# A change to a kernel

A Trainium2 kernel in raw Bass. Each change is traced through the code before it is run; then its result is given, and at the end why.

## The inputs

From the reference program:

~~~python
D_MODEL = 1024
BATCH = 1
SEQ = 512
DEPTH = 2
N_MIXERS = 4
HEAD_DIM = 64
GROUP_WIDTH = D_MODEL // N_MIXERS
GROUP_HEADS = GROUP_WIDTH // HEAD_DIM
DIFF_DIM = HEAD_DIM // 2
ROPE_THETA = 10000.0
Q_BLOCK = 128
GDN_CHUNK = 64
CONV_K = 4
D_FF = ((8 * D_MODEL // 3 + 255) // 256) * 256
RWKV_DECAY_LORA = 64
RWKV_A_LORA = 64
RWKV_V_LORA = 32
RWKV_G_LORA = 160
N_MOD = 9
EPS = 1e-6
LNX_EPS = 64e-5
SPLIT_SIZES = (
    3 * GROUP_WIDTH,
    3 * GROUP_WIDTH,
    3 * GROUP_WIDTH,
    GROUP_HEADS, GROUP_HEADS, GROUP_WIDTH,
    GROUP_WIDTH, GROUP_WIDTH, GROUP_WIDTH,
    RWKV_DECAY_LORA, RWKV_A_LORA, RWKV_G_LORA,
)
RWKV_START = 9 * GROUP_WIDTH + 2 * GROUP_HEADS + GROUP_WIDTH
kernel_name = "hybrid_parallel_heads_diff_stick_gdn_rwkv7_macaron_adaln"
~~~

The reference program's inputs, by name, type and shape:

~~~text
x: float32 [1, 512, 1024]
c: float32 [1, 1024]
ada_w: float32 [2, 1024, 9216]
ada_b: float32 [2, 9216]
norm_g: float32 [2, 3, 1024]
ffn_w13: float32 [2, 2, 1024, 5632]
ffn_w2: float32 [2, 2, 2816, 1024]
w_in: float32 [2, 1024, 3624]
w_out: float32 [2, 1024, 1024]
diff_qk_g: float32 [2, 2, 32]
diff_lambda: float32 [2, 4, 32]
diff_subln_g: float32 [2, 64]
gdn_conv_w: float32 [2, 4, 768]
gdn_a_log: float32 [2, 4]
gdn_dt_bias: float32 [2, 4]
gdn_norm_g: float32 [2, 64]
rwkv_mu: float32 [2, 1056]
rwkv_w0: float32 [2, 256]
rwkv_w_up: float32 [2, 64, 256]
rwkv_a0: float32 [2, 256]
rwkv_a_up: float32 [2, 64, 256]
rwkv_g_up: float32 [2, 160, 256]
rwkv_k_k: float32 [2, 256]
rwkv_k_a: float32 [2, 256]
rwkv_r_k: float32 [2, 4, 64]
rwkv_lnx_w: float32 [2, 256]
rwkv_lnx_b: float32 [2, 256]
rwkv_vmix_down: float32 [1, 1024, 32]
rwkv_vmix_mu: float32 [1, 32]
rwkv_v0: float32 [1, 256]
rwkv_vmix_up: float32 [1, 32, 256]
~~~

## The kernel

This version passes the check below. Parts that the changes do not touch are left out, as marked.

~~~python
from contextlib import ExitStack
import math
import numpy as np
import concourse.bass as bass
from concourse import mybir
F32 = mybir.dt.float32
ALU = mybir.AluOpType
ACT = mybir.ActivationFunctionType
AX = mybir.AxisListType
D, S, L = 1024, 512, 2
P = 128
KT = D // P
F = ((8 * D // 3 + 255) // 256) * 256
FT = F // P
# ... lines 15 to 20 left out
FH = FT // 2
ADA = 9 * D // 256
ADA_FIRST = 2 * D // 256
# ... lines 24 to 37 left out
for _name, _n in [("ident", 128), ("ones", 128), ("group32", 128), ("group64", 128), ("rot", 128),
# ... lines 39 to 41 left out
                  ("sel_beta", 256), ("sel_head", 512), ("reset", 512), ("eps", 1), ("lnx_eps", 1), ("one", 1)]:
# ... lines 43 to 62 left out
def constants():
# ... lines 64 to 69 left out
    put("ones", np.ones((P, P)))
# ... lines 71 to 85 left out
    put("neg_ones", -np.ones((P, P)))
# ... lines 87 to 99 left out
    put("eps", np.full((P, 1), EPS))
    put("lnx_eps", np.full((P, 1), LNX_EPS))
    put("one", np.ones((P, 1)))
# ... lines 103 to 107 left out
def trunk(nc, x_t, cond, params, lora, consts, rope_t, w_ada_start, w_ada_next, w_ada, w_13, w_2, w_proj, w_out, out_t):
    with ExitStack() as ctx:
# ... lines 110 to 122 left out
        h = sb("h", P, KT, S)
        xn = sb("xn", P, KT, S)
        x_lo = sb("x_lo", P, KT, S, dt=F32R, over=address["xn"])
        area = sb("area", P, 54, S)
        area_r = sb("area_r", P, 54, S, dt=F32R, over=address["area"])
        x_hi = area_r[:, X_HI:X_HI + KT, :]
        cst = sb("cst", P, NCONST)
        par = sb("par", P, NPARAM)
        rs = sb("rs", P, S)
        acc = sb("acc", P, 2, 256)
        condc = sb("condc", P, KT)
        mod = sb("mod", P, 72)
# ... lines 135 to 147 left out
        def sem(name):
            for a, b in (("ffn1_", "ffn_"), ("ffn2_", "ffn_"), ("mix_", "proj_"), ("dq_", "r_")):
                name = name.replace(a, b)
            if name not in signals:
                signals[name] = ctx.enter_context(nc.semaphore(name))
            return signals[name]
        def const(name, n=128, at=0, rows=P):
            a = CONSTS[name] + at
            return cst[0:rows, a:a + n]
# ... lines 157 to 159 left out
        def unit(u, a=0, b=S, r0=0, r1=P):
            return area[r0:r1, u, a:b]
        def units(u, n, k, w):
            return area[:, u:u + n, :].rearrange("p u s -> p (u s)").rearrange("p (k w) -> p k w", w=w)
        def bank(b, a=0, e=512, r0=0, r1=P):
            return ps[r0:r1, b, a:e]
# ... lines 166 to 178 left out
        class Weights:
# ... lines 180 to 194 left out
                eng.wait_ge(loaded[n % RING], 16 * (n // RING + 1))
                return ring[:, n % RING, 0:stream[n][1]]
            def high(self, act, stage, i, used, count):
                w = self.arrived(act, stage, "w", i)
                if i >= 2:
                    act.wait_ge(sem(used), count)
                act.activation(w_hi[:, i % 2, 0:w.shape[1]], w, ACT.Copy).then_inc(sem(f"{stage}_hi"), 1)
            def low(self, dve, stage, i):
                n = self.place(stage, "w", i)
                cols = stream[n][1]
                dve.wait_ge(sem(f"{stage}_hi"), i + 1)
                dve.tensor_tensor(w_lo[:, i % 2, 0:cols], ring[:, n % RING, 0:cols],
                                  w_hi[:, i % 2, 0:cols].bitcast(F32), ALU.subtract).then_inc(sem(f"{stage}_lo"), 1)
            def take(self, pe, stage, i):
                pe.wait_ge(sem(f"{stage}_lo"), i + 1)
                return w_hi[:, i % 2, :], w_lo[:, i % 2, :]
        def ada_signals(stage):
            return [f"{stage}_part", f"{stage}_acc", f"{stage}_ada"]
        def ada_sum(dve, stage, i, w=None):
            if w is None:
                w = weights.arrived(dve, stage, "a", i)
            if i >= 2:
                dve.wait_ge(sem(f"{stage}_ada"), i - 1)
            for k in range(KT):
                if k:
                    dve.wait_ge(sem(f"{stage}_part"), (KT - 1) * i + k)
                    ins = dve.scalar_tensor_tensor(out=acc[:, i % 2, :], in0=w[:, k * 256:k * 256 + 256],
                                                   scalar=condc[:, k:k + 1], in1=acc[:, i % 2, :],
                                                   op0=ALU.mult, op1=ALU.add)
                else:
                    ins = dve.tensor_scalar(acc[:, i % 2, :], w[:, 0:256], condc[:, 0:1], None, ALU.mult)
                ins.then_inc(sem(f"{stage}_part" if k < KT - 1 else f"{stage}_acc"), 1)
        def ada_columns(pe, stage, i, b, j):
            pe.wait_ge(sem(f"{stage}_acc"), i + 1)
            for e in range(2):
# ... lines 230 to 235 stand in the diff
            for k, ((wh, wl), (xh, xl)) in enumerate(terms):
                if ready:
                    pe.wait_ge(sem(ready), k // tiles + 1)
                for a, b in ((wh, xh), (wh, xl), (wl, xh)):
                    mm = pe.matmul(out, a, b, start=(i == 0), stop=(i == n - 1))
                    i += 1
            return mm
        order = []
        weights = Weights()
        previous = []
        def zero_previous(block, names):
            old = list(previous)
            previous.clear()
            previous.extend(names)
            for n in names:
                sem(n)
            @block.gpsimd
            def _(pool):
# ... lines 254 to 286 stand in the diff
        def modulation_dve(dve):
            link = in_order(dve, sem("mod_dve"))
            dve.wait_ge(sem("par_in"), 16)
            dl = prm("dlam", 0, 128).rearrange("p (a b d) -> p a b d", a=2, b=2)
            link(dve.tensor_tensor(lamt[:, 0:64].rearrange("p (a d) -> p a d", a=2),
                                   dl[:, :, 0, :], dl[:, :, 1, :], ALU.mult))
            link(dve.tensor_reduce(lamt[:, 64:66], lamt[:, 0:64].rearrange("p (a d) -> p a d", a=2),
                                   AX.X, ALU.add))
            link(dve.tensor_tensor(mod[:, 0:16], bank(4, 0, 16), prm("ada_b", 0, 16), ALU.add))
            norm_factor(dve, 0)
            dve.tensor_tensor(subg[:, :], prm("subln"), prm("one_minus"), ALU.mult)
            dve.wait_ge(sem("mod_exp"), 1)
            link(dve.tensor_tensor(lam[:, 2:3], lam[:, 0:1], lam[:, 1:2], ALU.subtract))
            link(dve.tensor_tensor(lam[:, 3:4], lam[:, 2:3], prm("lam_init"), ALU.add))
        def norm_factor(dve, n):
# ... lines 302 to 338 stand in the diff
                if k:
                    j = k - 1
                    dve.wait_ge(sem(f"{stage}_xhi"), j + 1)
                    dve.scalar_tensor_tensor(out=x_lo[:, j, :], in0=xn[:, j, :], scalar=mod[:, n * 24 + j:n * 24 + j + 1],
                                             in1=x_hi[:, j, :].bitcast(F32), op0=ALU.add, op1=ALU.subtract)\
                        .then_inc(sem(f"{stage}_xlo"), 1)
        def x_parts(k):
            return x_hi[:, k, :], x_lo[:, k, :]
        def ffn(n, stage, ada):
            n_ada = ADA - ADA_FIRST if ada else ADA_FIRST
            n_w = FT + 2 * KT
            def freed(i):
                return (f"{stage}_gate_up", i + 1) if i < FT else (f"{stage}_down", i - FT + 1)
            def part(w, f):
# ... lines 353 to 359 stand in the diff
                        sp.dma_start(par[:, :], params_l).then_inc(sem("par_in"), 16)
# ... lines 361 to 367 stand in the diff
                        while done < min(upto, n_ada):
                            if ada:
                                ada_columns(pe, stage, done, 4 if done < 4 else 5, 2 * (ADA_FIRST + done))
                            else:
                                ada_columns(pe, stage, done, 4, 2 * done)
                            done += 1
                    for f in range(FT):
                        w = weights.take(pe, stage, f)
                        if f >= 2:
                            pe.wait_ge(sem(f"{stage}_mul"), f - 1)
                        for up in range(2):
                            mm = product(pe, bank(2 * (f % 2) + up),
                                         [(part(w, 2 * k + up), x_parts(k)) for k in range(KT)],
                                         f"{stage}_xlo" if f + up == 0 else None)
                        mm.then_inc(sem(f"{stage}_gate_up"), 1)
                        columns(f)
                    pe.wait_ge(sem(f"{stage}_act_lo"), FT)
                    for i in range(2 * KT):
                        d, second = divmod(i, 2)
                        w = weights.take(pe, stage, FT + i)
                        if d >= 2 and not second:
                            pe.wait_ge(sem(f"{stage}_h"), d - 1)
                        for f in range(FH):
                            g = second * FH + f
                            for c, (a, b) in enumerate(((0, 1), (0, 0), (1, 1))):
                                mm = pe.matmul(bank(6 + d % 2), w[a][:, f * 128:f * 128 + 128], area_r[:, b * FT + g, :],
# ... lines 394 to 399 stand in the diff
                    for f in range(FT):
                        act.wait_ge(sem(f"{stage}_gate_up"), f + 1)
                        act.activation(unit(f), bank(2 * (f % 2)), ACT.Silu).then_inc(sem(f"{stage}_silu"), 1)
# ... lines 403 to 410 stand in the diff
                    def ada_next():
                        nonlocal done
                        if done < n_ada:
                            ada_sum(dve, stage, done)
                            done += 1
                    norm_dve(dve, n, stage)
                    for f in range(FT):
                        dve.wait_ge(sem(f"{stage}_silu"), f + 1)
                        dve.tensor_tensor(unit(f), bank(2 * (f % 2) + 1), unit(f), ALU.mult).then_inc(sem(f"{stage}_mul"), 1)
                        weights.low(dve, stage, f + 2)
                        dve.wait_ge(sem(f"{stage}_act_hi"), f + 1)
                        dve.tensor_tensor(area_r[:, f, :], unit(f), area_r[:, FT + f, :].bitcast(F32), ALU.subtract)\
                            .then_inc(sem(f"{stage}_act_lo"), 1)
                        ada_next()
                    if ada:
                        dve.wait_ge(sem(f"{stage}_ada"), 4)
                        dve.tensor_tensor(mod[:, 16:24], bank(4, 16, 24), prm("ada_b", 16, 8), ALU.add)\
                            .then_inc(sem(f"{stage}_mod"), 1)
                        dve.wait_ge(sem(f"{stage}_mod"), 1)
                        dve.tensor_scalar(half[:, 0:8], mod[:, 16:24], 0.5, None, ALU.mult).then_inc(sem(f"{stage}_mod"), 1)
                        dve.wait_ge(sem(f"{stage}_mod"), 2)
                    for i in range(FT + 2, n_w + 2):
                        if i < n_w:
                            weights.low(dve, stage, i)
                        ada_next()
                        d, second = divmod(i - FT - 2, 2)
                        if second:
                            residual_dve(dve, n, d, (f"{stage}_down", 2 * d + 2), f"{stage}_h")
                    if ada:
                        dve.wait_ge(sem(f"{stage}_ada"), n_ada)
                        dve.tensor_tensor(mod[:, 24:72], bank(5, 24, 72), prm("ada_b", 24, 48), ALU.add)\
                            .then_inc(sem(f"{stage}_mod"), 1)
                        dve.wait_ge(sem(f"{stage}_mod"), 3)
                        norm_factor(dve, 1)
                        norm_factor(dve, 2)
                        dve.tensor_copy(half[:, 8:16], mod[:, 40:48])
                        dve.tensor_scalar(half[:, 16:24], mod[:, 64:72], 0.5, None, ALU.mult)
# ... lines 448 to 452 left out
            for i in tiles_:
                last = dve.tensor_scalar(unit(CONV + i), unit(GDN_IN + i), prm("conv", 18 + i), None, ALU.mult)
            link(last)
            for back in range(1, 4):
                for i in tiles_:
                    last = dve.scalar_tensor_tensor(
                        out=unit(CONV + i, back, S), in0=unit(GDN_IN + i, 0, S - back),
                        scalar=prm("conv", (3 - back) * 6 + i), in1=unit(CONV + i, back, S), op0=ALU.mult, op1=ALU.add)
                    if back == 3:
                        last.then_inc(sem("conv_done"), 1)
                if back < 3:
                    link(last)
        def shift(dve, link, tiles_):
            for i in tiles_:
                r = 64 if i == 8 else P
                y, d = R_ + i, SHIFT + i % 2
                dve.tensor_tensor(unit(d, 1, S, 0, r), unit(y, 0, S - 1, 0, r), unit(y, 1, S, 0, r), ALU.subtract)
                last = dve.tensor_scalar(unit(d, 0, 1, 0, r), unit(y, 0, 1, 0, r), -1.0, None, ALU.mult)
            link(last)
            for i in tiles_:
                r = 64 if i == 8 else P
                y, d = R_ + i, SHIFT + i % 2
                last = dve.scalar_tensor_tensor(out=unit(y, 0, S, 0, r), in0=unit(d, 0, S, 0, r),
                                                scalar=prm("mu", i, 1, 0, r), in1=unit(y, 0, S, 0, r),
                                                op0=ALU.mult, op1=ALU.add)
            link(last)
        def projection():
            n_u = len(W_IN_UNITS)
            with nc.Block(no_gpsimd_drain=True) as block:
                zero_previous(block, norm_signals("proj") + ["proj_hi", "proj_lo", "proj_done", "proj_copied_act",
                                                             "proj_copied_dve", "conv_dve", "conv_done", "conv_silu",
                                                             "shift_dve"])
                @block.sync
                def _(sp):
# ... lines 487 to 493 stand in the diff
                        if u >= 4:
                            pe.wait_ge(sem("proj_copied_dve" if u % 2 else "proj_copied_act"), (u - 4) // 2 + 1)
                        product(pe, bank(u % 4),
                                [(tuple(x[:, k * 256 + u % 2 * 128:k * 256 + u % 2 * 128 + 128] for x in w), x_parts(k))
                                 for k in range(KT)], None if u else "proj_xlo").then_inc(sem("proj_done"), 1)
                @block.scalar
                def _(act):
                    norm_act(act, 1, "proj")
                    for u in range(0, n_u, 2):
                        act.wait_ge(sem("proj_done"), u + 1)
                        act.activation(unit(u), bank(u % 4), ACT.Copy).then_inc(sem("proj_copied_act"), 1)
                        if u // 2 + 2 < n_u // 2:
                            weights.high(act, "proj", u // 2 + 2, "proj_done", u + 2)
                        if GDN_IN + 2 <= u < GDN_IN + 8:
                            for i in (u - GDN_IN - 2, u - GDN_IN - 1):
                                act.wait_ge(sem("conv_done"), i + 1)
                                act.activation(unit(GDN_IN + i), unit(CONV + i), ACT.Silu).then_inc(sem("conv_silu"), 1)
                @block.vector
                def _(dve):
                    conv_link, shift_link = in_order(dve, sem("conv_dve")), in_order(dve, sem("shift_dve"))
                    norm_dve(dve, 1, "proj")
                    for u in range(1, n_u, 2):
                        if u // 2 + 2 < n_u // 2:
                            weights.low(dve, "proj", u // 2 + 2)
                        dve.wait_ge(sem("proj_done"), u + 1)
                        dve.tensor_copy(unit(u), bank(u % 4)).then_inc(sem("proj_copied_dve"), 1)
                        dve.wait_ge(sem("proj_copied_dve"), u // 2 + 1)
                        dve.wait_ge(sem("proj_copied_act"), u // 2 + 1)
                        here = [v for v in (u - 1, u)]
                        if GDN_IN <= u < GDN_IN + 6:
                            convolve(dve, conv_link, [v - GDN_IN for v in here])
                        here = [v - R_ for v in here if v >= R_]
                        if here:
                            shift(dve, shift_link, here)
        def diff_attention():
# ... lines 529 to 531 left out
            scale = 32 ** -0.5
# ... lines 533 to 536 left out
            with nc.Block(no_gpsimd_drain=True) as block:
                zero_previous(block, ["dq_sq", "dq_ss", "dq_ln", "dq_rs", "dq_scaled", "dq_rot", "dq_dve",
# ... lines 539 to 542 left out
                def _(sp):
                    sp.dma_start(area[:, ROPE:ROPE + 2, :], rope_t).then_inc(sem("rope_in"), 16)
                @block.tensor
                def _(pe):
# ... lines 547 to 562 left out
                    def scores(i):
                        hh, q = divmod(i, TT)
# ... lines 565 to 576 left out
                    def turn(i):
                        hh, q = divmod(i, TT)
# ... lines 579 to 585 left out
                    def value(i):
                        hh, q = divmod(i, TT)
# ... lines 588 to 607 left out
                def _(act):
                    for u in range(4):
                        act.wait_ge(sem("dq_ss"), u + 1)
                        act.activation(unit(RS + u), bank(u), ACT.Ln, bias=const("eps", 1), scale=1.0 / 32)\
                            .then_inc(sem("dq_ln"), 1)
                    for u in range(4):
                        act.wait_ge(sem("dq_ln"), u + 1)
                        act.activation(unit(RS + u), unit(RS + u), ACT.Exp, scale=-0.5).then_inc(sem("dq_rs"), 1)
# ... lines 616 to 619 left out
                    for i in range(n_it + 2):
                        if i < n_it:
                            hh, q = divmod(i, TT)
# ... lines 623 to 626 left out
                            for c in range(2):
                                s = 8 * (i % DEPTH) + c
                                act.activation(unit(PR + 2 * (i % DEPTH) + c, 0, n), bank(2 * (i % DEPTH) + c, 0, n), ACT.Exp,
                                               bias=st[:, s + 2:s + 3], scale=scale, accum_out=st[:, s + 4:s + 5])\
# ... lines 631 to 639 left out
                    for p in range(2):
                        act.wait_ge(sem("do_ss"), p + 1)
                        act.activation(unit(RS + p), bank(p), ACT.Ln, bias=const("eps", 1), scale=1.0 / 64)\
                            .then_inc(sem("do_ln"), 1)
                    for p in range(2):
                        act.wait_ge(sem("do_ln"), p + 1)
                        act.activation(unit(RS + p), unit(RS + p), ACT.Exp, scale=-0.5).then_inc(sem("do_rs"), 1)
                @block.vector
                def _(dve):
# ... lines 649 to 667 left out
                    for i in range(n_it + 1):
                        if i < n_it:
# ... lines 670 to 675 left out
                            dve.tensor_scalar(st[:, s + 2:s + 4], st[:, s:s + 2], -scale, None, ALU.mult)\
# ... lines 677 to 689 left out
                        if i in (n_it // 2 + 3, n_it):
                            p = i // n_it
                            dve.wait_ge(sem("d_pv"), n_it // 2 * (p + 1))
                            dve.tensor_copy(xn[:, p, :], bank(7)).then_inc(sem("d_o"), 1)
                            dve.wait_ge(sem("d_o"), 2 * p + 1)
                            dve.tensor_tensor(unit(SQ + p), xn[:, p, :], xn[:, p, :], ALU.mult).then_inc(sem("d_o"), 1)
                    for p in range(2):
                        dve.wait_ge(sem("do_rs"), p + 1)
                        dve.scalar_tensor_tensor(out=xn[:, p, :], in0=xn[:, p, :], scalar=subg[:, 0:1],
                                                 in1=unit(RS + p), op0=ALU.mult, op1=ALU.mult)
        def stick_breaking():
# ... lines 701 to 713 left out
            with nc.Block(no_gpsimd_drain=True) as block:
                zero_previous(block, ["s_q", "sv_t", "sv_nat", "s_z", "s_sp", "s_l0", "s_l", "s_arg", "s_a",
# ... lines 716 to 765 left out
                def _(act):
# ... lines 767 to 771 left out
                    for i in range(NH + 2):
# ... lines 773 to 780 left out
                        if i < NH:
# ... lines 782 to 787 left out
                            for step in range(1, 3):
                                for k in range(N_U):
                                    act.wait_ge(sem("s_sp"), 3 * N_U * i + N_U * (step - 1) + k + 1)
                                    t = whole(TMP, i, k)
                                    if step == 1:
                                        ins = act.activation(t, t, ACT.Exp, scale=-1.0)
                                    else:
                                        ins = act.activation(t, t, ACT.Ln, bias=const("one", 1))
                                    ins.then_inc(sem("s_sp"), 1)
                @block.vector
                def _(dve):
# ... lines 799 to 813 left out
                    for p in range(2):
                        dve.wait_ge(sem("s_pv"), 2 * p + 2)
                        dve.tensor_copy(xn[:, 2 + p, :], bank(6 + p))
        def gdn_prepare():
            SQ, RS, EG, RB, GG, GDIF = FREE, FREE + 4, FREE + 8, FREE + 10, FREE + 11, FREE + 12
            with nc.Block(no_gpsimd_drain=True) as block:
                zero_previous(block, ["g_x", "g_sp", "g_rows", "g_sq", "g_ss", "g_ln", "g_rs",
# ... lines 821 to 825 left out
                def _(sp):
                    sp.dma_start(area[:, LORA_U:LORA_U + 2, :].rearrange("p u s -> p (u s)")[:, 0:NLORA],
                                 of(lora).rearrange("l p n -> (l p) n")).then_inc(sem("lora_in"), 16)
                    sp.wait_ge(sem("lora_in"), 16)
# ... lines 830 to 854 left out
                def _(act):
# ... lines 856 to 860 left out
                    act.activation(gg, gg, ACT.Exp, scale=-1.0).then_inc(sem("g_sp"), 1)
                    act.activation(nea[0:8, :], prm("a_log", 0, 1, 0, 8), ACT.Exp).then_inc(sem("g_sp"), 1)
                    act.wait_ge(sem("g_sp"), 3)
                    act.activation(gg, gg, ACT.Ln, bias=const("one", 1, 0, 8)).then_inc(sem("g_sp"), 1)
# ... lines 865 to 870 left out
                    for u in range(4):
                        act.wait_ge(sem("g_ss"), u + 1)
                        act.activation(unit(RS + u), bank(u), ACT.Ln, bias=const("eps", 1)).then_inc(sem("g_ln"), 1)
                    for u in range(4):
                        act.wait_ge(sem("g_ln"), u + 1)
                        act.activation(unit(RS + u), unit(RS + u), ACT.Exp, scale=-0.5).then_inc(sem("g_rs"), 1)
# ... lines 877 to 919 left out
        def rwkv_prepare():
# ... lines 921 to 923 left out
            with nc.Block(no_gpsimd_drain=True) as block:
                zero_previous(block, ["r_sig", "r_lora", "r_gates", "r_lw", "r_dve", "r_sq", "r_ss",
# ... lines 926 to 962 left out
                def _(act):
# ... lines 964 to 967 left out
                    for u, b, c in ((30, 0, "w0"), (32, 2, "a0"), (34, 6, "v0")):
                        for p in range(2):
                            act.activation(unit(u + p), bank(b + p), ACT.Sigmoid, bias=prm(c, p)).then_inc(sem("r_gates"), 1)
                    for p in range(2):
                        act.activation(unit(R_GATE + p), bank(4 + p), ACT.Copy).then_inc(sem("r_gates"), 1)
                    for p in range(2):
                        act.wait_ge(sem("r_ss"), p + 1)
                        act.activation(unit(44 + p), bank(p), ACT.Ln, bias=const("eps", 1)).then_inc(sem("r_ln"), 1)
                    for p in range(2):
                        act.wait_ge(sem("r_ln"), p + 1)
                        act.activation(unit(44 + p), unit(44 + p), ACT.Exp, scale=-0.5).then_inc(sem("r_rs"), 1)
# ... lines 979 to 981 left out
                    act.activation(two(46), two(34), ACT.Exp, scale=-1.0).then_inc(sem("r_e"), 1)
# ... lines 983 to 1043 left out
        def delta_rules():
# ... lines 1045 to 1081 left out
            with nc.Block(no_gpsimd_drain=True) as block:
                zero_previous(block, ["c_init", "c_decay", "c_dif", "c_exp", "c_mask", "c_mats", "c_evac",
# ... lines 1084 to 1087 left out
                def _(pe):
# ... lines 1089 to 1148 left out
                    def right_sides(t):
                        pe.wait_ge(sem("c_zc"), t + 1)
                        pe.wait_ge(sem("c_xa"), x_sum(t, LEVELS - 1, 1))
                        for i in range(8):
                            mixer, hh = divmod(i, 4)
# ... lines 1154 to 1156 left out
                        for i in range(8):
                            mixer, hh = divmod(i, 4)
# ... lines 1159 to 1172 left out
                    def scan_y(c):
                        t, cp = divmod(c, 2)
# ... lines 1175 to 1179 left out
                        for mp in range(4):
                            mixer, pair = divmod(mp, 2)
# ... lines 1182 to 1193 left out
                        for mp in range(4):
                            mixer, pair = divmod(mp, 2)
# ... lines 1196 to 1219 left out
                def _(act):
                    def copy_y(c):
                        act.wait_ge(sem("c_y"), c + 1)
                        act.activation(xn[:, 4:8, 64 * c:64 * c + 64], b8(5)[:, 0:4, :], ACT.Copy)\
# ... lines 1224 to 1261 left out
                def _(dve):
                    def scan_u(c):
                        t, cp = divmod(c, 2)
# ... lines 1265 to 1300 left out
                            dve.tensor_tensor(nt[:, c:d, :], b4(g)[:, 2:4, :], strict, ALU.mult)
                            dve.tensor_tensor(qt[:, b:c, :], b4(2 + g)[:, 0:2, :], di[:, a:a + 2, :], ALU.mult)
                            dve.tensor_tensor(qt[:, c:d, :], b4(2 + g)[:, 2:4, :], incl, ALU.mult)\
                                .then_inc(sem("c_evac"), 1)
                        dve.wait_ge(sem("c_late"), t + 1)
                        for g in range(2):
                            dve.tensor_tensor(aak[:, 2 * g:2 * g + 2, :], b4(6 + g)[:, 0:2, :], strict, ALU.mult)
                            last = dve.tensor_tensor(qrk[:, 2 * g:2 * g + 2, :], b4(6 + g)[:, 2:4, :], incl, ALU.mult)
                        last.then_inc(sem("c_late_evac"), 1)
                        for s in range(LEVELS):
                            if s == 0:
                                for g in range(2):
                                    dve.wait_ge(sem("c_ns"), 2 * LEVELS * t + g + 1)
                                    dve.tensor_tensor(xt_bd[:, 4 * g:4 * g + 4, :], nss[0][:, 4 * g:4 * g + 4, :],
                                                      ident4, ALU.add).then_inc(sem("c_xa"), 1)
                                for g in range(2):
                                    dve.wait_ge(sem("c_w"), 2 * LEVELS * t + g + 1)
                                    dve.tensor_tensor(x_bd[:, 4 * g:4 * g + 4, :], b4(g), ident4, ALU.add)\
                                        .then_inc(sem("c_xa"), 1)
                                continue
                            if t and s in (1, 3):
                                scan_u(2 * (t - 1) + s // 2)
                            for g in range(2):
                                last = s == LEVELS - 1
                                for xt in ((True,) if last else (False, True)):
                                    dve.wait_ge(sem("c_xp"), x_prod(t, s, g, xt and not last))
                                    a = bd4(xt_bd if xt else x_bd, g)
                                    dve.tensor_tensor(a, a, bank((6 if xt else 2) + g), ALU.add).then_inc(sem("c_xa"), 1)
                            if t and s in (1, 3):
                                scan_t(2 * (t - 1) + s // 2)
                    for c in (2 * TT - 2, 2 * TT - 1):
                        scan_u(c)
                        scan_t(c)
        def mix_out():
# ... lines 1335 to 1341 stand in the diff
                @block.tensor
                def _(pe):
                    for p in range(2):
                        mm = pe.matmul(bank(4 + p), const("group64"), xn[:, 6 + p, :], start=True, stop=True)
                    mm.then_inc(sem("m_mean"), 1)
                    for u in range(4):
                        pe.wait_ge(sem("m_sq"), u + 1)
                        pe.matmul(bank(u), const("group64"), unit(SQ + u), start=True, stop=True).then_inc(sem("m_ss"), 1)
                    for d in range(KT):
                        if d % 2 == 0:
                            w = weights.take(pe, "mix", d // 2)
                        if d >= 2:
                            pe.wait_ge(sem("mix_added"), d - 1)
# ... lines 1355 to 1360 stand in the diff
                        weights.high(act, "mix", i, "", 0)
                    for q in range(2):
                        act.activation(x_hi[:, 2 * q:2 * q + 2, :], xn[:, 2 * q:2 * q + 2, :], ACT.Copy)\
                            .then_inc(sem("m_xhi"), 1)
                    for u in range(4):
                        act.wait_ge(sem("m_ss"), u + 1)
                        act.activation(unit(RS + u), bank(u), ACT.Ln, scale=1.0 / 64,
                                       bias=const("eps" if u < 2 else "lnx_eps", 1)).then_inc(sem("m_ln"), 1)
                    for u in range(4):
                        act.wait_ge(sem("m_ln"), u + 1)
                        act.activation(unit(RS + u), unit(RS + u), ACT.Exp, scale=-0.5).then_inc(sem("m_rs"), 1)
                    for q in (2, 3):
# ... lines 1373 to 1380 stand in the diff
                    def low_part(q):
                        dve.wait_ge(sem("m_xhi"), q + 1)
                        dve.tensor_tensor(x_lo[:, 2 * q:2 * q + 2, :], xn[:, 2 * q:2 * q + 2, :],
                                          x_hi[:, 2 * q:2 * q + 2, :].bitcast(F32), ALU.subtract).then_inc(sem("m_xlo"), 1)
                    for p in range(2):
                        dve.tensor_tensor(unit(SQ + p), xn[:, 4 + p, :], xn[:, 4 + p, :], ALU.mult).then_inc(sem("m_sq"), 1)
                    dve.wait_ge(sem("m_mean"), 1)
                    for p in range(2):
                        dve.scalar_tensor_tensor(out=xn[:, 6 + p, :], in0=bank(4 + p), scalar=-1.0 / 64, in1=xn[:, 6 + p, :],
                                                 op0=ALU.mult, op1=ALU.add).then_inc(sem("m_dev"), 1)
                    dve.wait_ge(sem("m_dev"), 2)
                    for p in range(2):
                        dve.tensor_tensor(unit(SQ + 2 + p), xn[:, 6 + p, :], xn[:, 6 + p, :], ALU.mult).then_inc(sem("m_sq"), 1)
                    for i in range(2):
                        weights.low(dve, "mix", i)
                    for q in range(2):
                        low_part(q)
                    for u in range(4):
                        dve.wait_ge(sem("m_rs"), u + 1)
                        last = dve.scalar_tensor_tensor(out=xn[:, 4 + u, :], in0=xn[:, 4 + u, :],
                                                        scalar=prm("gdn_g") if u < 2 else prm("lnx_w", u - 2),
                                                        in1=unit(RS + u), op0=ALU.mult, op1=ALU.mult)
                    link(last)
                    dve.tensor_tensor(xn[:, 4:6, :], xn[:, 4:6, :], area[:, GATE:GATE + 2, :], ALU.mult)\
                        .then_inc(sem("m_ready"), 1)
                    for p in range(2):
                        last = dve.scalar_tensor_tensor(out=xn[:, 6 + p, :], in0=xn[:, 6 + p, :], scalar=prm("lnx_b", p),
                                                        in1=unit(BONUS + p), op0=ALU.add, op1=ALU.add)
                    link(last)
                    dve.tensor_tensor(xn[:, 6:8, :], xn[:, 6:8, :], area[:, R_GATE:R_GATE + 2, :], ALU.mult)\
                        .then_inc(sem("m_ready"), 1)
# ... lines 1412 to 1419 stand in the diff
            def of(a):
                return a[bass.ds(layer, 1)]
            params_l = of(params).rearrange("l p n -> (l p) n")
            def blocks(stage, kind, array, *index):
                for i in range(array.shape[1 + len(index)]):
                    a = of(array)
                    for x in (*index, i):
                        a = a[:, x]
                    yield (stage, kind), (a.rearrange("l p n -> (l p) n"), array.shape[-1])
            def streamed(blocks_):
                for (stage, kind), block in blocks_:
                    order.append((stage, kind, sum(o[:2] == (stage, kind) for o in order)))
                    stream.append(block)
            def beside(product_blocks, stage, array):
                rest = [((stage, "a"), b) for _, b in blocks("", "", array)]
                return (x for i, b in enumerate(product_blocks) for x in [b, *rest[i - 2:i - 1 if i >= 2 else 0]])
            streamed(beside([*blocks("ffn1", "w", w_13, 0), *blocks("ffn1", "w", w_2, 0)], "ffn1", w_ada))
            streamed(blocks("proj", "w", w_proj))
            streamed(blocks("mix", "w", w_out))
            streamed(beside([*blocks("ffn2", "w", w_13, 1), *blocks("ffn2", "w", w_2, 1)], "ffn2", w_ada_next))
            ffn(0, "ffn1", True)
            projection()
            diff_attention()
            stick_breaking()
            gdn_prepare()
            rwkv_prepare()
            delta_rules()
            mix_out()
            ffn(2, "ffn2", False)
            with nc.Block(no_gpsimd_drain=True) as block:
                zero_previous(block, [])
                @block.vector
                def _(dve):
                    for s in loaded:
                        dve.sem_clear(s)
        with nc.Block() as block:
            @block.sync
            def _(sp):
                sp.dma_start(out_t, h[:, :, :]).then_inc(sem("stored"), 16)
                sp.wait_ge(sem("stored"), 16)
def pack(inputs):
# ... lines 1461 to 1467 left out
    x_t = np.ascontiguousarray(f["x"][0].T.reshape(KT, P, S).transpose(1, 0, 2))
    cond = np.ascontiguousarray(f["c"][0].reshape(KT, P).T)
# ... lines 1470 to 1472 left out
    w13 = f["ffn_w13"].reshape(L, 2, D, 2, FT, P).transpose(0, 1, 2, 4, 3, 5).reshape(L, 2, D, 2 * F)
    w_13 = blocks(w13, 256)
    w_2 = blocks(f["ffn_w2"].reshape(L, 2, 2, F // 2, D), P)
    w_2 = np.ascontiguousarray(w_2.transpose(0, 1, 3, 2, 4, 5).reshape(L, 2, 2 * KT, P, FH * P))
    w_in = np.zeros((L, D, len(W_IN_UNITS) * P), np.float32)
# ... lines 1478 to 1518 left out
    return {"x_t": x_t, "cond": cond, "params": par, "lora": lora, "consts": constants(), "rope_t": rope(),
            "w_ada_start": w_ada_start, "w_ada_next": w_ada_next, "w_ada": w_ada, "w_13": w_13,
            "w_2": w_2, "w_proj": w_proj, "w_out": w_out}
def kernel(**inputs):
# ... lines 1523 to 1527 left out
    out = nc.dram_tensor("out_t", (P, KT, S), F32, kind="ExternalOutput").ap()
# ... lines 1529 to 1531 left out
    return np.ascontiguousarray(got.transpose(1, 0, 2).reshape(D, S).T.reshape(1, S, D))
~~~

## The check

Each version is built for the chip and then run in the instruction-level simulator with its race detector on. The run must end, and the outputs must be finite and agree with the reference within bounds. A version can fail by a data race, a semaphore race, a deadlock, NaN or inf, wrong values, a read of memory that it has not written, or a refusal by the build. The simulator fills memory that was never written with NaN and refuses most reads of bytes that still belong to an earlier tile. The race detector takes semaphore waits and drains, with what follows from them, as order. Queue order serves between TensorE's matmuls and transposes, except in the row-tile case below; on another engine it does not order a compute instruction's write after an earlier compute instruction's read, whatever the distance. It also counts as data races, when nothing orders them, two engines on one PSUM bank and 32-partition quadrant, reads included; two matmuls from different row tiles of one tiling mode into one bank and quadrant; and two Pool instructions in which different Q7 cores both read or both write the same 16 partitions, the cores being counted from each operand's start partition. A wait on an engine's compute instruction covers its earlier compute instructions. Most reads of SBUF or PSUM bytes last written under another tensor's name are refused, padding included.

## Change 1, to the kernel above

~~~diff
--- before.py
+++ after.py
@@ -230,6 +230,11 @@
                 mm = pe.matmul(bank(b, j + e, j + e + 1), acc[:, i % 2, e * 128:e * 128 + 128], const("ones", 1),
                                start=True, stop=True)
             mm.then_inc(sem(f"{stage}_ada"), 1)
+        def square(act, stage, k, out):
+            act.activation(out, h[:, k, :], ACT.Square).then_inc(sem(f"{stage}_sq"), 1)
+        def square_sum(pe, stage, k, squares):
+            pe.wait_ge(sem(f"{stage}_sq"), k + 1)
+            pe.matmul(bank(0), const("ones"), squares, start=(k == 0), stop=(k == KT - 1))
         def product(pe, out, terms, ready=None, tiles=1):
             n = 3 * len(terms)
             i = 0
@@ -254,33 +259,40 @@
                 for n in old:
                     pool.sem_clear(sem(n))
         with nc.Block(no_gpsimd_drain=True) as block:
-            zero_previous(block, ["start_in", "start_done", "start_c", "start_x"] + [f"start_w{i}" for i in range(4)] + ada_signals("start"))
+            zero_previous(block, ["start_in", "start_done", "start_c", "start_x", "start_sq"] + [f"start_w{i}" for i in range(4)] + ada_signals("start"))
             @block.sync
             def _(sp):
                 sp.dma_start(condc[:, :], cond).then_inc(sem("start_in"), 16)
                 for i in range(ADA_FIRST):
                     sp.dma_start(area[:, 4 * i:4 * i + 4, :].rearrange("p u s -> p (u s)"), w_ada_start[i])\
-                        .then_inc(sem(f"start_w{i // 2}"), 16)
-                    if i == 0:
+                        .then_inc(sem("start_w0" if i == 0 else f"start_w{1 + i // 3}"), 16)
+                    if i == 1:
                         sp.dma_start(cst[:, :], consts).then_inc(sem("start_c"), 16)
-                sp.dma_start(h[:, :, :], x_t).then_inc(sem("start_x"), 16)
+                    if i == 5:
+                        sp.dma_start(h[:, :, :], x_t).then_inc(sem("start_x"), 16)
                 sp.wait_ge(sem("start_x"), 16)
             @block.scalar
             def _(act):
                 act.wait_ge(sem("start_in"), 16)
                 act.activation(condc[:, :], condc[:, :], ACT.Silu).then_inc(sem("start_done"), 1)
+                act.wait_ge(sem("start_x"), 16)
+                for k in range(KT):
+                    square(act, "start", k, xn[:, k, :])
             @block.vector
             def _(dve):
                 dve.memset(area[:, V_FIRST:V_FIRST + 2, :], 0.0)
                 dve.wait_ge(sem("start_done"), 1)
                 for i in range(ADA_FIRST):
-                    dve.wait_ge(sem(f"start_w{i // 2}"), 32)
+                    dve.wait_ge(sem("start_w0" if i == 0 else f"start_w{1 + i // 3}"),
+                                16 if i == 0 else (32, 48, 32)[i // 3])
                     ada_sum(dve, "start", i, area[:, 4 * i:4 * i + 4, :].rearrange("p u s -> p (u s)"))
             @block.tensor
             def _(pe):
                 pe.wait_ge(sem("start_c"), 16)
                 for i in range(ADA_FIRST):
                     ada_columns(pe, "start", i, 4, 2 * i)
+                for k in range(KT):
+                    square_sum(pe, "start", k, xn[:, k, :])
         def modulation_act(act):
             act.wait_ge(sem("mod_dve"), 2)
             act.activation(lam[:, 0:2], lamt[:, 64:66], ACT.Exp).then_inc(sem("mod_exp"), 1)
@@ -302,37 +314,28 @@
             return dve.scalar_tensor_tensor(out=nscale[:, n * 8:n * 8 + 8], in0=mod[:, n * 24 + 8:n * 24 + 16],
                                             scalar=1.0, in1=prm("norm_g", n * 8, 8), op0=ALU.add, op1=ALU.mult)
         def norm_signals(stage):
-            return [f"{stage}_{s}" for s in ("sq", "sqa", "ss", "rstd", "xs", "xhi", "xlo")]
-        def norm_pe(pe, stage):
-            for k in range(KT):
-                pe.wait_ge(sem(f"{stage}_sq" if k % 2 else f"{stage}_sqa"), k // 2 + 1)
-                mm = pe.matmul(bank(6), const("ones"), xn[:, k, :], start=(k == 0), stop=(k == KT - 1))
-            mm.then_inc(sem(f"{stage}_ss"), 1)
+            return [f"{stage}_{s}" for s in ("rstd", "xs", "xhi", "xlo")]
         def norm_act(act, n, stage):
-            for k in range(0, KT, 2):
-                act.activation(xn[:, k, :], h[:, k, :], ACT.Square).then_inc(sem(f"{stage}_sqa"), 1)
-            for i in range(2):
-                weights.high(act, stage, i, "", 0)
             if n == 0:
                 modulation_act(act)
-            act.wait_ge(sem(f"{stage}_ss"), 1)
-            act.activation(rs[:, :], bank(6), ACT.Ln, bias=const("eps", 1), scale=1.0 / D)\
+            act.activation(rs[:, :], bank(0), ACT.Ln, bias=const("eps", 1), scale=1.0 / D)\
                 .then_inc(sem(f"{stage}_rstd"), 1)
             act.wait_ge(sem(f"{stage}_rstd"), 1)
             act.activation(rs[:, :], rs[:, :], ACT.Exp, scale=-0.5).then_inc(sem(f"{stage}_rstd"), 1)
+            for i in range(2):
+                weights.high(act, stage, i, "", 0)
             for k in range(KT):
                 act.wait_ge(sem(f"{stage}_xs"), k + 1)
                 act.activation(x_hi[:, k, :], xn[:, k, :], ACT.Identity, bias=mod[:, n * 24 + k:n * 24 + k + 1])\
                     .then_inc(sem(f"{stage}_xhi"), 1)
         def norm_dve(dve, n, stage):
-            for k in range(1, KT, 2):
-                dve.tensor_tensor(xn[:, k, :], h[:, k, :], h[:, k, :], ALU.mult).then_inc(sem(f"{stage}_sq"), 1)
-            for i in range(2):
-                weights.low(dve, stage, i)
             if n == 0:
                 modulation_dve(dve)
             dve.wait_ge(sem(f"{stage}_rstd"), 2)
             for k in range(KT + 1):
+                if k == 2:
+                    for i in range(2):
+                        weights.low(dve, stage, i)
                 if k < KT:
                     dve.scalar_tensor_tensor(out=xn[:, k, :], in0=h[:, k, :], scalar=nscale[:, n * 8 + k:n * 8 + k + 1],
                                              in1=rs[:, :], op0=ALU.mult, op1=ALU.mult).then_inc(sem(f"{stage}_xs"), 1)
@@ -353,7 +356,7 @@
                 return tuple(x[:, f * 128:f * 128 + 128] for x in w)
             with nc.Block(no_gpsimd_drain=True) as block:
                 zero_previous(block, norm_signals(stage) + ada_signals(stage) + (["par_in", "mod_dve", "mod_exp"] if ada else []) + [
-                    f"{stage}_{x}" for x in ("hi", "lo", "gate_up", "silu", "mul", "act_hi", "act_lo", "down", "h", "mod")])
+                    f"{stage}_{x}" for x in ("hi", "lo", "gate_up", "silu", "mul", "act_hi", "act_lo", "down", "h", "mod", "sq")])
                 @block.sync
                 def _(sp):
                     if ada:
@@ -361,7 +364,6 @@
                     weights.load(sp, stage)
                 @block.tensor
                 def _(pe):
-                    norm_pe(pe, stage)
                     done = 0
                     def columns(upto):
                         nonlocal done
@@ -394,6 +396,9 @@
                                                start=(g == 0 and c == 0), stop=(g == FT - 1 and c == 2))
                         mm.then_inc(sem(f"{stage}_down"), 1)
                         columns(FT + i - 1)
+                        if i >= 2 and not second:
+                            square_sum(pe, stage, d - 1, xn[:, d - 1, :])
+                    square_sum(pe, stage, KT - 1, xn[:, KT - 1, :])
                 @block.scalar
                 def _(act):
                     norm_act(act, n, stage)
@@ -403,8 +408,13 @@
                         weights.high(act, stage, f + 2, *freed(f))
                         act.wait_ge(sem(f"{stage}_mul"), f + 1)
                         act.activation(area_r[:, FT + f, :], unit(f), ACT.Copy).then_inc(sem(f"{stage}_act_hi"), 1)
-                    for i in range(FT + 2, n_w):
-                        weights.high(act, stage, i, *freed(i - 2))
+                    for i in range(FT + 2, n_w + 2):
+                        if i < n_w:
+                            weights.high(act, stage, i, *freed(i - 2))
+                        d, second = divmod(i - FT - 2, 2)
+                        if second:
+                            act.wait_ge(sem(f"{stage}_h"), d + 1)
+                            square(act, stage, d, xn[:, d, :])
                 @block.vector
                 def _(dve):
                     done = 0
@@ -487,7 +497,6 @@
                     weights.load(sp, "proj")
                 @block.tensor
                 def _(pe):
-                    norm_pe(pe, "proj")
                     for u in range(n_u):
                         if u % 2 == 0:
                             w = weights.take(pe, "proj", u // 2)
@@ -1335,7 +1344,7 @@
             SQ, RS = 30, 34
             with nc.Block(no_gpsimd_drain=True) as block:
                 zero_previous(block, ["m_mean", "m_dev", "m_sq", "m_ss", "m_ln", "m_rs", "m_dve", "m_ready",
-                                      "mix_done", "mix_added", "mix_hi", "mix_lo", "m_xhi", "m_xlo"])
+                                      "mix_done", "mix_added", "mix_hi", "mix_lo", "mix_sq", "m_xhi", "m_xlo"])
                 @block.sync
                 def _(sp):
                     weights.load(sp, "mix")
@@ -1355,6 +1364,9 @@
                         product(pe, bank(6 + d % 2),
                                 [(tuple(x[:, k * 256 + d % 2 * 128:k * 256 + d % 2 * 128 + 128] for x in w), x_parts(k))
                                  for k in range(KT)], None if d else "m_xlo", 2).then_inc(sem("mix_done"), 1)
+                        if d:
+                            square_sum(pe, "mix", d - 1, unit(30 + (d - 1) % 2))
+                    square_sum(pe, "mix", KT - 1, unit(31))
                 @block.scalar
                 def _(act):
                     for i in range(2):
@@ -1373,8 +1385,11 @@
                         act.wait_ge(sem("m_ready"), q - 1)
                         act.activation(x_hi[:, 2 * q:2 * q + 2, :], xn[:, 2 * q:2 * q + 2, :], ACT.Copy)\
                             .then_inc(sem("m_xhi"), 1)
-                    for i in range(2, 4):
-                        weights.high(act, "mix", i, "mix_done", 2 * i - 2)
+                    for d in range(KT):
+                        if d % 2 and d // 2 + 2 < 4:
+                            weights.high(act, "mix", d // 2 + 2, "mix_done", d + 1)
+                        act.wait_ge(sem("mix_added"), d + 1)
+                        square(act, "mix", d, unit(30 + d % 2))
                 @block.vector
                 def _(dve):
                     link = in_order(dve, sem("m_dve"))
@@ -1412,8 +1427,8 @@
                     for q in (2, 3):
                         low_part(q)
                     for d in range(KT):
-                        if d % 2 == 0 and d // 2 + 2 < 4:
-                            weights.low(dve, "mix", d // 2 + 2)
+                        if d in (2, 4):
+                            weights.low(dve, "mix", d // 2 + 1)
                         residual_dve(dve, 1, d, ("mix_done", d + 1), "mix_added")
         tri_keep = const("tri_keep")
         with nc.Fori(0, L) as layer:
~~~

### Trace

1. The hunks, in order.
   - New helpers. `square` runs ACT Square of h[k] and increments `{stage}_sq`. `square_sum` runs a PE ones-matmul into bank 0.
   - Start block: DMA order and `start_w*` counts change. Squares go to xn and sums to bank 0, with new `start_sq`.
   - Norm: `norm_pe` and the squares go. Ln reads bank 0, and weight splits 0 and 1 move later.
   - ffn: `sq` joins the signal list. PE adds sums in the down phase, and ACT adds squares into xn.
   - projection: the `norm_pe` call goes.
   - mix_out: `mix_sq`, squares in units 30 and 31, sums in bank 0, and moved `high` and `low` calls.

2. Start loads. ADA_FIRST = 2*1024//256 = 8. i=0 gives w0 16. i=1,2 give `start_w1` 32. i=3,4,5 give `start_w2` 48. i=6,7 give `start_w3` 32. The waits are 16 and `(32, 48, 32)[i // 3]`: i=1 waits 32, i=4 waits 48, i=7 waits 32. Each is the full total, so no partial DMA count can satisfy a wait. This matches the Trainium skill's DMA page, where only the full count means landed data.

3. Start squares. ACT waits `start_x` 16 before reading h. PE waits `start_c` 16 before `const("ones")`, then `start_sq` k+1 before reading xn[k]. Eight distinct xn slices are used, so none is overwritten. ada columns use bank 4 and the sums bank 0. The sum opens with start at k=0 and closes at k=7. Written before read, under the name xn.

4. Does bank 0 keep the sum until Ln reads it? The ffn1 ACT stream reads `bank(0)` first among its PSUM uses, after the block boundary. PE's first write to bank 0 in ffn1 is product f=0, behind `ffn_xlo` >= 1. That follows DVE's wait on `xhi` 1, and ACT issued xhi after Ln and Exp, with `rstd` waited. In projection u=0 also uses bank 0 and waits `proj_xlo`. Other banks may be written earlier, but Ln does not read those. The removed `ss` wait is covered by the block boundary.

5. Moved weight splits. ACT runs high(0) and high(1) after `rstd`, before the xhi loop. DVE emits xs for k=0, xs for k=1 and xlo for j=0, then at k=2 low(0) and low(1). xlo j=0 needs xhi 1, which needs xs 1 and the two highs, and those wait only on loads. PE `take` waits `lo` 1, and its product waits xlo by k. No cycle exists. nscale for n=0 is written before two `link` calls on the same engine, whose waits cover it.

6. ffn down phase. F = 2816, FT = 22. The ACT loop offset i-FT-2 runs 0..15, with squares for d=0..7 after `ffn_h` d+1. The `high` calls stay at i < n_w. PE at i=2 sums 0, at i=4 sums 1, at i=14 sums 6, and after the loop 7. All eight are covered once, with start at 0 and stop at 7.

7. Can PE waiting for sq 1 at i=2 starve its supplier? ACT offset 0 waits down 1, offset 1 waits down 2, then h 1. DVE offset 1 does low(FT+3), an ada sum, and residual 0 on down 2. PE passed down 2 at i=1. That ada sum, index 23, waits ada 22, supplied by PE `columns(22)` at i=1. PE at i=2 needs only 23 sums, given at DVE offset 0. In a middle trip, offset 3's ada index 25 waits ada 24, which PE gives at i=3, after sum 0. Sum 0 depends only on offset 1. At the end, square 7 waits h 8, behind down 16, which PE increments before sum 7. No cycle.

8. Does an xn square overwrite x_lo, which shares the address, while gate products read it? Square 0 needs h 1, behind down 2, which comes after all gate_up matmuls on PE. Besides the weights, the down products read area_r only. Each xn slice is written once and read under its own name, and the next norm, if any, overwrites it only in a later block. Bank 0 in this phase was last read by ACT's Silu f=20. Sum 0 waits for a later ACT instruction, so that read is covered. Down uses banks 6 and 7, and ada uses 4 and 5. The body of `residual_dve` is left out; PE's existing `h` counts of one per d fit the wait d+1.

9. mix_out storage. Square d writes unit 30+d%2. At d=2, unit 30 is reused while sum 0 reads it. Is that ordered? Square 2 waits `mix_added` 3, after `mix_done` 3, whose matmul follows sum 0 in PE order. At d=7, product 7 follows sum 5, which read unit 31. The Trainium skill's PSUM page states matmuls complete in program order. The final `unit(31)` equals 30+7%2. The earlier m_sq contents of units 30 and 31 were read by PE before product 0. x_hi must lie beyond ffn's 44 area_r units, since both are live there, so it avoids unit 30. Bank 0 held m_ss, read by an ACT Ln that `mix_sq` 1 covers. No open window remains.

10. mix_out weights. At d=1 `high(2)` waits mix_done 2, and at d=3 `high(3)` waits mix_done 4. The slot's former products are 0,1 and 2,3, so the counts fit. DVE low(2) at d=2 and low(3) at d=4 come after those products through `mix_hi`. PE take(2) at d=4 needs lo 3. By then PE has passed sum 2, which needs ACT square 2 and mix_added 3, all reachable. take(3) at d=6 needs lo 4, from DVE after residual 3 and ACT high(3) on mix_done 4. Neither waits on product 6.

11. Names. `mix_sq` becomes `proj_sq`, and `ffn1_sq` and `ffn2_sq` become `ffn_sq`. Projection no longer uses proj_sq. The mix list clears it during ffn2, and ffn_sq is cleared during projection and in the closing block. `start_sq` is cleared in the ffn1 block and not counted again. Each count starts at zero in both layers.

12. Values. h is final for each norm: after start, after each ffn's residuals, and after mix. Ln keeps scale 1/D with eps. The riskiest new access is ACT's reuse of unit 30 at d=2. It is closed by `act.wait_ge(sem("mix_added"), d + 1)` through `mix_done`. No fault stands, so the forecast is a pass.

Verdict before the run: it passes the check (chance of passing: 90 in 100).

### Result

The version passed the check.

## Why change 1 passed

A near version deadlocked:

~~~text
DeadlockException: Deadlock detected!
simulate(): machine quiescent with 20 timeline(s) still parked — deadlock:
  core 0 I-10950: parked on SemWait { wait: SyncWait { sync_type: semaphore, id: 140, ant_name: Some("proj_lo"), wait_mode: sem_ge_imm, wait_value: Some(3), wait_reg: None }, receive_overhead_ns: 0 }
  core 0 I-7912: parked on SemWait { wait: SyncWait { sync_type: semaphore, id: 246, ant_name: Some("proj_sq"), wait_mode: sem_ge_imm, wait_value: Some(1), wait_reg: None }, receive_overhead_ns: 29 }
[cut]
~~~

From that version to this one:

~~~diff
--- before.py
+++ after.py
@@ -1390,6 +1390,4 @@
                             weights.high(act, "mix", d // 2 + 2, "mix_done", d + 1)
                         act.wait_ge(sem("mix_added"), d + 1)
-                        if d >= 2:
-                            act.wait_ge(sem("mix_done"), d)
                         square(act, "mix", d, unit(30 + d % 2))
                 @block.vector
@@ -1430,6 +1428,6 @@
                         low_part(q)
                     for d in range(KT):
-                        if d % 2 == 0 and d // 2 + 2 < 4:
-                            weights.low(dve, "mix", d // 2 + 2)
+                        if d in (2, 4):
+                            weights.low(dve, "mix", d // 2 + 1)
                         residual_dve(dve, 1, d, ("mix_done", d + 1), "mix_added")
         tri_keep = const("tri_keep")
~~~

It could most easily have broken in `mix_out`, between the weight split and the new squares. ACT now reaches `weights.high` for block 2 only at d=1, behind square 0, which waits `mix_added` 1. DVE issues `if d in (2, 4)` with `weights.low(dve, "mix", d // 2 + 1)`, so the low split of block 2 comes after residuals 0 and 1. ACT therefore gets its counts first. At d=4 DVE splits block 3 after residual 3, and ACT's high of block 3 needs its load, `mix_done` 4 and square 2.

The near version issued `weights.low(dve, "mix", d // 2 + 2)` at d=0. DVE waited for `mix_hi` 3 before residual 0, ACT could not produce it before `mix_added` 1, and residual 0 produces that count: a cycle in the code. `mix_` becomes `proj_` in `sem`, so the message fits. The park on `proj_sq` 1 is likely the PE wait of sum 0, and the one on `proj_lo` 3 likely SP's in `weights.load`. The waits of DVE and ACT are not in the printed part.

The other differing line, `act.wait_ge(sem("mix_done"), d)`, plays no part. `mix_added` d+1 already implies `mix_done` d+1, whose matmul follows sum d-2 on PE.

On a chip. No chip run of this version is shown, and a pass in the simulator leaves that open.

The trace in hindsight. The forecast was right. Step 10 decided it: it places low(2) at d=2 and low(3) at d=4, and finds every count they need reachable without product 6. It does not spell out that a low split at d=0 would close a cycle through square 0. Step 12 names the reuse of unit 30 as the riskiest access; that is ordered, and the near run shows the split order to be the tighter place. Recounted and standing: indices 22 and 23 of the ada sums, `down` 16, offsets 0 to 15. Step 8 rested on the left-out body of `residual_dve`, step 5 on the left-out `in_order`, and step 9 inferred the place of `x_hi`. The pass settles these doubts for the simulator.

To carry over. When a new wait on another engine's result is put ahead of a producer in one queue, list for that other engine everything it waits on before giving that result, and check for the first trip that none of it comes from the delayed producer.
